# A change to a kernel

A Trainium2 kernel in raw Bass for eight cores. Each change is traced through the code before it is run; then its result is given, and at the end why.

## The inputs

From the reference program:

~~~python
D_MODEL = 1024
BATCH = 4
SEQ = 4096
DEPTH = 1
LRU_WIDTH = D_MODEL // 2
LRU_BLOCKS = 8
LRU_BLOCK_DIM = LRU_WIDTH // LRU_BLOCKS
CONV_WIDTH = 4
RG_C = 8.0
LRU_MIN_RAD = 0.9
LRU_MAX_RAD = 0.999
RET_HEADS = 8
RET_HEAD_DIM = 64
RET_WIDTH = RET_HEADS * RET_HEAD_DIM
CHUNK = 128
ROPE_BASE = 10000.0
D_FF = 4 * D_MODEL
EPS = 1e-6
IN_SPLITS = (LRU_WIDTH, LRU_WIDTH, RET_WIDTH, RET_WIDTH, RET_WIDTH, RET_WIDTH, D_MODEL, D_MODEL)
D_IN = sum(IN_SPLITS)
def setup_inputs(seed: int = 0) -> dict:
    key = jax.random.key(seed)
    ks = jax.random.split(key, 20)
    L = DEPTH
    def nrm(k, shape, fan_in):
        return jax.random.normal(k, shape, jnp.float32) * fan_in ** -0.5
    u = jax.random.uniform(ks[9], (L, LRU_WIDTH), jnp.float32)
    rad2 = u * (LRU_MAX_RAD ** 2 - LRU_MIN_RAD ** 2) + LRU_MIN_RAD ** 2
    a_real = 0.5 * jnp.log(rad2)
    lru_lambda = -jnp.log(jnp.expm1(-a_real))
    return {
        "x": jax.random.normal(ks[0], (BATCH, SEQ, D_MODEL), jnp.float32),
        "norm1_g": 1.0 + 0.05 * jax.random.normal(ks[1], (L, D_MODEL), jnp.float32),
        "w_in": nrm(ks[2], (L, D_MODEL, D_IN), D_MODEL),
        "conv_w": nrm(ks[3], (L, CONV_WIDTH, LRU_WIDTH), CONV_WIDTH),
        "conv_b": 0.02 * jax.random.normal(ks[4], (L, LRU_WIDTH), jnp.float32),
        "lru_wr": nrm(ks[5], (L, LRU_BLOCKS, LRU_BLOCK_DIM, LRU_BLOCK_DIM), LRU_BLOCK_DIM),
        "lru_br": 0.02 * jax.random.normal(ks[6], (L, LRU_BLOCKS, LRU_BLOCK_DIM), jnp.float32),
        "lru_wi": nrm(ks[7], (L, LRU_BLOCKS, LRU_BLOCK_DIM, LRU_BLOCK_DIM), LRU_BLOCK_DIM),
        "lru_bi": 0.02 * jax.random.normal(ks[8], (L, LRU_BLOCKS, LRU_BLOCK_DIM), jnp.float32),
        "lru_lambda": lru_lambda,
        "w_branch_a": nrm(ks[10], (L, LRU_WIDTH, D_MODEL), LRU_WIDTH),
        "w_branch_b": nrm(ks[11], (L, RET_WIDTH, D_MODEL), RET_WIDTH),
        "w_out": nrm(ks[12], (L, D_MODEL, D_MODEL), D_MODEL),
        "norm2_g": 1.0 + 0.05 * jax.random.normal(ks[13], (L, D_MODEL), jnp.float32),
        "w_ff1": nrm(ks[14], (L, D_MODEL, D_FF), D_MODEL),
        "w_ff2": nrm(ks[15], (L, D_FF, D_MODEL), D_FF),
        "norm_f_g": 1.0 + 0.05 * jax.random.normal(ks[16], (D_MODEL,), jnp.float32),
    }
~~~

## The kernel

This version passes the check below. Parts that the changes do not touch are left out, as marked.

~~~python
import contextlib
import math
import numpy as np
import concourse.bass as bass
import concourse.mybir as mybir
from concourse.bass_utils import run_bass_kernel_spmd
F32 = mybir.dt.float32
BF16 = mybir.dt.bfloat16
AF = mybir.ActivationFunctionType
ALU = mybir.AluOpType
AX = mybir.AxisListType
D = 1024
# ... lines 13 to 15 left out
T = 512
NST = TOK // T
NALL = 2 * NST
LAST = NALL - 1
# ... lines 20 to 25 left out
        self.sems = sems
        self.seen = {}
    def wait_ge(self, name, val):
        if self.seen.get(name, 0) < val:
            self.seen[name] = val
            self.e.wait_ge(self.sems[name], val)
def pe_walk(do):
    def stats(nm, st, *chunks):
        for c in chunks:
            do(nm, st, c)
# ... lines 36 to 56 stand in the diff
        do("k", st, 3)
        do("gate", st, 3)
# ... lines 59 to 71 stand in the diff
    do("gate", st, 1)
# ... lines 73 to 80 stand in the diff
    do("v", st, 3)
    do("tq", st, 0)
    do("ga", st, 0)
    do("ga", st, 1)
    do("sc", st, 0)
    do("ga", st, 2)
    do("ga", st, 3)
    do("tq", st, 1)
    for t in range(4):
# ... lines 90 to 117 stand in the diff
                do("n2", st, j - 1)
        if nx:
            do("xa", nx, 0)
        do("n2", st, 7)
        if nx:
            for j in range(1, 4):
                do("xa", nx, j)
# ... lines 125 to 153 left out
def build_nc():
    nc = bass.Bass("TRN2", target_bir_lowering=False)
    def din(name, shape, dt=F32):
        return nc.dram_tensor(name, list(shape), dt, kind="ExternalInput").ap()
# ... lines 158 to 164 left out
    def sb(name, shape, dt=F32):
# ... lines 166 to 168 left out
    def heads(ap):
        return ap.rearrange("p (h d) -> p h d", h=8)
# ... lines 171 to 184 left out
    v_t = [sb(f"v_t{t}", [128, T], BF16) for t in range(4)]
    kdm = [sb(f"kdm{i}", [128, T], BF16) for i in range(2)]
    sgr = [sb(f"sgr{t}", [128, T]) for t in range(4)]
    rt = [[sb(f"rt{i}", [128, T]) for i in range(2)], [sgr[2], sgr[3]]]
    xa_ext = [sb(f"xa_ext{j}", [128, T + 3]) for j in range(4)]
    rl = [sb(f"rl{i}", [128, T]) for i in range(2)]
    gg = [sb(f"gg{i}", [128, T]) for i in range(2)] + [sgr[0], sgr[1]]
    L4b = [sb(f"L4_{i}", [128, T]) for i in range(2)]
    R = sb("R", [128, 3840])
    Rb = R.bitcast(BF16)
    def deep(i):
        return hidf[:, i * T:(i + 1) * T]
# ... lines 197 to 207 left out
    kvt = R[:, 0:T].rearrange("p (j n) -> p j n", j=4)
    tmp2 = R[:, T:2 * T]
    sqr = R[:, 2 * T:3 * T]
# ... lines 211 to 213 left out
    scT = [Rb[:, (10 + 2 * i) * T:(12 + 2 * i) * T].rearrange("p (a j n) -> p a j n", a=2, j=4) for i in range(2)]
# ... lines 215 to 222 stand in the diff
    stbf = [sb(f"stbf{i}", [128, 4, 128], BF16) for i in range(2)]
# ... lines 224 to 244 left out
    PB = [nc.alloc_psum_tensor(f"psP{i}", [128, 512], F32).ap() for i in range(2)]
    FB = [nc.alloc_psum_tensor(f"psF{i}", [128, 512], F32).ap() for i in range(2)]
# ... lines 247 to 254 left out
    for kind, st, i in walk:
        if kind in ("n1", "n2", "nf"):
# ... lines 257 to 259 left out
    for st in range(NALL):
        if st <= NST:
            h_no["n1", st] = len(h_no)
        if st >= NST:
            if st < LAST:
# ... lines 265 to 267 left out
    for st in range(NALL):
# ... lines 269 to 275 stand in the diff
            rope_no[nm, st, t] = len(rope_no)
    def ropes_upto(st):
        return 4 * st + 4 if st < NST else 4 * NST + 8 * (st - NST) + 8
# ... lines 279 to 285 stand in the diff
        held[bank] = u
# ... lines 287 to 294 stand in the diff
        elif kind in ("gate", "sc"):
            fill("X", (kind, st, i))
            fill("Y", (kind, st, i))
        elif kind in ("pa", "pb"):
# ... lines 299 to 304 stand in the diff
        n, c = 4 * st + i, 4 * m + i
        if nm in ("q", "k"):
            return "d_rope", rope_no[u] + 1
        if nm == "v":
            return "a_v", n + 1
        if nm == "gr":
            return "d_gr", c + 1
        if nm == "xa":
# ... lines 313 to 318 stand in the diff
            return "d_kv", st + 1
# ... lines 320 to 323 left out
        if nm == "gate":
# ... lines 325 to 331 left out
        if nm in ("pa", "pb", "wo", "f2"):
# ... lines 333 to 338 left out
        return (tile, BLK[kind] + (i // 4 if kind in ("sa", "sb", "pa", "pb", "wo", "f1", "f2") else 0))
    def finished(kind, st, i):
        m = st - NST
        if kind in ("sa", "sb", "pa", "pb", "wo"):
# ... lines 343 to 350 left out
    for pos, (kind, st, i) in enumerate(walk):
        if kind in BLK:
# ... lines 353 to 360 left out
    for key in w_order:
        if key not in w_place:
            s = min(range(4), key=lambda s: w_end[in_slot[s]][0])
            w_loads.append((key[1], s, in_slot[s], w_end[in_slot[s]][1]))
# ... lines 365 to 371 stand in the diff
        part = "a" if c < 4 else "b" if c < 8 else "c"
        if st > NST + 1:
            return "l_ya" if c < 4 else "l_yb", 16 * (st - NST - 1)
        return f"l_x{part}{st % 2}", 16 * (st // 2 + 1)
# ... lines 376 to 382 stand in the diff
             + ["l_xa0", "l_xa1", "l_xb0", "l_xb1", "l_xc0", "l_xc1", "l_ya", "l_yb", "l_ca", "l_cb", "l_cs", "s_oa", "s_ob"]
             + [f"l_w{i}" for i in range(4)] + [f"l_i{i}" for i in range(4)] + [f"l_c{b}" for b in range(30)])
    stack = contextlib.ExitStack()
    with stack:
        sems = {n: stack.enter_context(nc.semaphore(n)) for n in names}
        block = stack.enter_context(nc.Block())
        @block.sync
        def _(sync):
            q = Queue(sync, sems)
            def load_x(st):
                b = st % 2
                if st >= 2:
                    q.wait_ge("a_sq", stat_no["n1", st - 2, 7] + 1)
                    q.wait_ge("d_h", 8 * h_no["n1", st - 2] + 8)
                sync.dma_start(out=xbuf[b][:, 0:4 * T], in_=x_d[st][:, 0:4 * T]).then_inc(sems[f"l_xa{b}"], 16)
                sync.dma_start(out=xbuf[b][:, 4 * T:8 * T],
                               in_=x_d[st][:, 4 * T:8 * T]).then_inc(sems[f"l_xb{b}"], 16)
# ... lines 400 to 433 left out
        def _(pe):
# ... lines 435 to 439 left out
            def bank(b, u):
                if prior[b, u] is not None:
# ... lines 442 to 450 stand in the diff
                    q.wait_ge("d_one", 1)
# ... lines 452 to 455 left out
            def by_channel(nm, st, i):
# ... lines 457 to 462 left out
                ins.then_inc(sems["pe_" + nm], 1)
            def by_token(nm, st, t):
# ... lines 465 to 470 left out
                ins.then_inc(sems["pe_" + nm], 1)
            def gate(st, j):
# ... lines 473 to 481 left out
            def kv_prefix(st):
                q.wait_ge("p_kdc", 4 * st + 4)
                q.wait_ge("a_v", 4 * st + 4)
# ... lines 485 to 539 left out
            def branch(nm, st, j):
                wab = weights(nm, st, j).rearrange("p (s c n) -> p s c n", s=2, c=4)
                cols = slice((j % 4) * 128, (j % 4 + 1) * 128)
                if nm == "pa":
                    q.wait_ge("p_ya", 4 * (st - NST) + 4)
                else:
                    q.wait_ge("a_yb", 4 * (st - NST) + 4)
# ... lines 547 to 550 left out
                ins.then_inc(sems["pe_" + nm], 1)
            def w_out(st, j):
                w3 = v3(weights("wo", st, j), 8)
                out = two(("wo", st, j))
                for c in range(8):
                    q.wait_ge("p_m", 8 * (st - NST) + c + 1)
# ... lines 557 to 567 left out
            def ffn2(st, z):
                w3 = v3(weights("f2", st, z), 32)
# ... lines 570 to 576 stand in the diff
                if part == 3:
                    ins.then_inc(sems["pe_f2"], 1)
            def do(kind, st, i):
                if kind in ("n1", "n2", "nf"):
                    stat(kind, st, i)
                elif kind in ("xa", "ga", "sa", "sb"):
# ... lines 583 to 607 left out
        def _(a):
            q = Queue(a, sems)
            held_set = [""]
            def tables(*names):
                if held_set[0] not in names:
                    held_set[0] = names[0]
                    a.preload_act_table_set(names[0])
            EXP, SQRT, LN, GELU = ("exp_and_others", "sqrt_and_others", "natural_log_exp_and_others",
                                   "gelu_apprx_tanh_and_others")
            def square(nm, st, c):
                k = stat_no[nm, st, c]
                if nm == "n1":
                    q.wait_ge(*x_in(st, c))
                else:
                    q.wait_ge("d_wo" if nm == "n2" else "d_f2", 8 * (st - NST) + c + 1)
                if k >= 3:
                    q.wait_ge("pe_st", k - 2)
                a.activation(out=sqb[:, k % 3, :], in_=xT[st % 2][:, c, :], func=AF.Square).then_inc(sems["a_sq"], 1)
            def norm(nm, st):
# ... lines 627 to 638 left out
                a.activation(out=rstd[w], in_=SB_, func=AF.Ln, bias=epsc, scale=1.0).then_inc(sems["a_ln"], 1)
                q.wait_ge("a_ln", i + 1)
                a.activation(out=rstd[w], in_=rstd[w], func=AF.Exp, scale=-0.5).then_inc(sems["a_rs"], 1)
            def xa(st, j):
                n = 4 * st + j
                q.wait_ge("pe_xa", n + 1)
# ... lines 645 to 657 stand in the diff
                if n == 0:
# ... lines 659 to 668 left out
                a.activation(out=lru(L2d, L22, st, j), in_=GX, func=AF.Tanh, bias=hbr[:, j:j + 1],
                             scale=0.5).then_inc(sems["a_tr"], 1)
# ... lines 671 to 674 left out
                elif j >= 2:
                    q.wait_ge("p_ya", 4 * m + j - 1)
                else:
                    q.wait_ge("pe_o", 4 * m)
                a.activation(out=lru(L3d, L32, st, j), in_=GY, func=AF.Tanh, bias=hbi[:, j:j + 1],
                             scale=0.5).then_inc(sems["a_ti"], 1)
            def decays(st, j):
                n = 4 * st + j
                L2, L4 = lru(L2d, L22, st, j), lru(L4d, L4b, st, j)
                q.wait_ge("a_tr", n + 1)
                if st > NST:
                    q.wait_ge("d_sc", n - 1)
                elif st > 0:
                    q.wait_ge("d_sc", n - 3)
                tables(EXP, LN)
                a.activation(out=L4, in_=L2, func=AF.Exp, bias=n4sp[:, j:j + 1],
                             scale=n4sp[:, j:j + 1]).then_inc(sems["a_a"], 1)
                a.activation(out=L2, in_=L2, func=AF.Exp, bias=n8sp[:, j:j + 1],
                             scale=n8sp[:, j:j + 1]).then_inc(sems["a_a2"], 1)
            def factor(st, j):
                n = 4 * st + j
                L2 = lru(L2d, L22, st, j)
                q.wait_ge("a_a2", n + 1)
                tables(SQRT)
                a.activation(out=L2, in_=L2, func=AF.Sqrt, bias=sixt, scale=-1.0 / 16.0).then_inc(sems["a_mu"], 1)
            def gelu(st, j):
                m = st - NST
                q.wait_ge("pe_ga", 4 * m + j + 1)
                if m > 0:
                    q.wait_ge("p_ya", 4 * m)
# ... lines 705 to 711 stand in the diff
                q.wait_ge("pe_gr", 4 * m + t + 1)
                q.wait_ge("p_rope", ropes_upto(st))
                if m > 0:
                    q.wait_ge("p_yb", 4 * m)
# ... lines 716 to 722 stand in the diff
                q.wait_ge("pe_tq", c + 1)
                if c >= 1:
                    q.wait_ge("pe_sc", c)
                if st > NST:
                    q.wait_ge("p_ya", 4 * (st - NST) + 4)
                a.copy(out=qTs, in_=pT[:, 0:4, :]).then_inc(sems["a_qt"], 1)
                a.copy(out=kTs, in_=pT[:, 4:8, :]).then_inc(sems["a_kt"], 1)
            def ret_square(st, t):
                c = 4 * (st - NST) + t
# ... lines 732 to 738 stand in the diff
                    q.wait_ge("pe_o", c - 1)
                a.copy(out=stbf[c % 2], in_=st32).then_inc(sems["a_stb"], 1)
            def ret_norm(st, t):
                c = 4 * (st - NST) + t
                q.wait_ge("d_rd", c + 1)
                tables(LN)
                a.activation(out=ssq, in_=ssq, func=AF.Ln, bias=epsc, scale=1.0 / 64.0).then_inc(sems["a_l2"], 1)
                q.wait_ge("a_l2", c + 1)
                a.activation(out=ssq, in_=ssq, func=AF.Exp, bias=lnq, scale=-0.5).then_inc(sems["a_e2"], 1)
            def ret_out(st, t):
                q.wait_ge("pe_ty", 4 * (st - NST) + t + 1)
# ... lines 750 to 771 stand in the diff
                part = slice(half * 4 * T, (half + 1) * 4 * T)
                a.dma_start(out=out_d[m][:, part],
                            in_=xbuf[st % 2][:, part]).then_inc(sems["s_ob" if half else "s_oa"], 16)
# ... lines 775 to 793 stand in the diff
                value(st, 2)
# ... lines 795 to 819 stand in the diff
                qk(st, 0)
                for j in range(4):
                    gelu(st, j)
# ... lines 823 to 865 stand in the diff
                nx = st + 1 if st < LAST else None
                for c in range(8):
                    square("n2", st, c)
                if nx:
                    xa(nx, 0)
# ... lines 871 to 912 left out
            a.activation(out=nsp, in_=lam, func=AF.Exp, scale=-1.0).then_inc(sems["a_sp"], 1)
            q.wait_ge("a_sp", 1)
            q.wait_ge("d_one", 5)
            a.activation(out=nsp, in_=nsp, func=AF.Ln, bias=onec, scale=1.0).then_inc(sems["a_sp"], 1)
# ... lines 917 to 930 left out
        def _(v):
            q = Queue(v, sems)
            def apply_h(nm, st, c):
# ... lines 934 to 947 left out
            def apply_out(st, c):
                q.wait_ge("a_rs", norm_no["nf", st] + 1)
                x = xT[st % 2][:, c, :]
                v.scalar_tensor_tensor(out=x, in0=x, scalar=gf[:, c:c + 1], in1=rstd[0], op0=ALU.mult,
                                       op1=ALU.mult).then_inc(sems["d_xf"], 1)
            def conv(st, j):
                n, xc = 4 * st + j, lru(xc4, xc2, st, j)
                q.wait_ge("a_xa", n + 1)
# ... lines 956 to 964 left out
                v.tensor_scalar(out=xc, in0=xa_ext[j][:, 0:T], scalar1=convw[:, j, 0:1], scalar2=convb[:, j:j + 1],
                                op0=ALU.mult, op1=ALU.add).then_inc(sems["d_cv"], 1)
                for k in range(1, 4):
                    q.wait_ge("d_cv", 4 * n + k)
                    v.scalar_tensor_tensor(out=xc, in0=xa_ext[j][:, k:k + T], scalar=convw[:, j, k:k + 1], in1=xc,
                                           op0=ALU.mult, op1=ALU.add).then_inc(sems["d_cv"], 1)
            def gated(st, j):
                L3 = lru(L3d, L32, st, j)
                q.wait_ge("a_ti", 4 * st + j + 1)
                v.scalar_tensor_tensor(out=L3, in0=L3, scalar=1.0, in1=lru(xc4, xc2, st, j), op0=ALU.add,
                                       op1=ALU.mult).then_inc(sems["d_u"], 1)
            def scan(st, j):
                n, L3 = 4 * st + j, lru(L3d, L32, st, j)
                q.wait_ge("p_um", n + 1)
                q.wait_ge("a_a", n + 1)
                if st > 0:
                    q.wait_ge("p_hs", n - 3)
                if st == NST:
                    q.wait_ge("d_flag", 1)
                v.tensor_tensor_scan(out=L3, data0=lru(L4d, L4b, st, j), data1=L3, initial=hstate[:, j:j + 1],
                                     op0=ALU.mult, op1=ALU.add).then_inc(sems["d_sc"], 1)
            def rope(nm, st, t):
# ... lines 987 to 993 stand in the diff
                q.wait_ge("pe_" + nm, 4 * (st if nm == "k" else st - NST) + t + 1)
# ... lines 995 to 999 left out
                v.tensor_tensor(out=heads(r1), in0=P3, in1=cs, op=ALU.mult).then_inc(sems["d_r1"], 1)
                v.tensor_tensor(out=heads(r2)[:, :, 0:32], in0=P3[:, :, 32:64], in1=s_lo,
                                op=ALU.mult).then_inc(sems["d_r1"], 1)
                v.tensor_tensor(out=heads(r2)[:, :, 32:64], in0=P3[:, :, 0:32], in1=s_hi,
                                op=ALU.mult).then_inc(sems["d_rope"], 1)
            def state_add(i, u):
                q.wait_ge("pe_kv", i + 1)
# ... lines 1007 to 1013 stand in the diff
# ... lines 1014 to 1019 left out
                v.tensor_tensor(out=st32, in0=st32, in1=kvt, op=ALU.add).then_inc(sems["d_st"], 1)
# ... lines 1021 to 1027 stand in the diff
                q.wait_ge("l_cb", 16)
                q.wait_ge("a_kt", c + 1)
                if st > NST:
                    q.wait_ge("p_ya", 4 * (st - NST) + 4)
# ... lines 1032 to 1040 left out
            def ret_sum(st, t):
                q.wait_ge("a_s2", 4 * (st - NST) + t + 1)
                v.tensor_reduce(out=ssq, in_=heads(sqr), op=ALU.add, axis=AX.X).then_inc(sems["d_rd"], 1)
            def ret_scale(st, t):
                c = 4 * (st - NST) + t
# ... lines 1046 to 1057 stand in the diff
                                       op1=ALU.mult).then_inc(sems["d_" + nm], 1)
# ... lines 1059 to 1107 stand in the diff
                decayed_scores(st, 0)
# ... lines 1109 to 1119 left out
            def merge(st):
# ... lines 1121 to 1134 stand in the diff
                        apply_h("n1", nx, j)
            def ffn(st):
                nx = st + 1 if st < LAST else None
                for c in range(8):
                    apply_h("n2", st, c)
# ... lines 1140 to 1220 left out
        def _(p):
            q = Queue(p, sems)
            def load_x(st):
                b = st % 2
                q.wait_ge("s_oa", 16 * (st - 2 - NST + 1))
                p.dma_start(out=xbuf[b][:, 0:4 * T], in_=x_d[st][:, 0:4 * T]).then_inc(sems["l_ya"], 16)
                q.wait_ge("s_ob", 16 * (st - 2 - NST + 1))
                q.wait_ge("d_rope", ropes_upto(st - 2))
                p.dma_start(out=xbuf[b][:, 4 * T:XW], in_=x_d[st][:, 4 * T:XW]).then_inc(sems["l_yb"], 16)
            def conv_bf16(st, j):
# ... lines 1231 to 1242 left out
            def gated_in(st, j):
                n, L3 = 4 * st + j, lru(L3d, L32, st, j)
                q.wait_ge("d_u", n + 1)
                q.wait_ge("a_mu", n + 1)
                p.tensor_tensor(out=L3, in0=L3, in1=lru(L2d, L22, st, j), op=ALU.mult).then_inc(sems["p_um"], 1)
            def carry(st, j):
                q.wait_ge("d_sc", 4 * st + j + 1)
                p.tensor_copy(out=hstate[:, j:j + 1],
                              in_=lru(L3d, L32, st, j)[:, T - 1:T]).then_inc(sems["p_hs"], 1)
            def lru_out(st, j):
# ... lines 1253 to 1257 left out
                p.tensor_tensor(out=yaT[:, j, :], in0=gg[j], in1=lru(L3d, L32, st, j),
                                op=ALU.mult).then_inc(sems["p_ya"], 1)
            def rope(nm, st, t):
                i = rope_no[nm, st, t]
                r1, r2 = rt[i % 2]
                q.wait_ge("d_rope", i + 1)
                if st == NST and nm == "q":
                    q.wait_ge("pe_kv", NST)
                if st > NST:
                    q.wait_ge("pe_tq", 4 * (st - NST))
                if st > 0 and nm == "k":
                    q.wait_ge("p_kdc", 4 * (st - 1) + t + 1)
                p.tensor_tensor(out=(q_r if nm == "q" else k_r)[t], in0=r1, in1=r2,
                                op=ALU.add).then_inc(sems["p_rope"], 1)
# ... lines 1272 to 1284 left out
            def state_decay(st, t):
                c = 4 * (st - NST) + t
                q.wait_ge("d_st", NST + c)
                q.wait_ge("a_stb", c + 1)
                p.tensor_tensor(out=st32, in0=st32, in1=cdec.unsqueeze(2).broadcast_to([128, 4, 128]),
                                op=ALU.mult).then_inc(sems["p_st"], 1)
            def ret_gate(st, t):
# ... lines 1292 to 1296 left out
                p.tensor_tensor(out=ybt, in0=tmp2, in1=sgr[t], op=ALU.mult).then_inc(sems["p_yb"], 1)
            def merge_sum(st, j):
# ... lines 1299 to 1305 stand in the diff
                if u == 0:
                    q.wait_ge("pe_wo", 8 * (st - NST) + 8)
                    q.wait_ge("p_m", 8 * (st - NST) + 8)
                    q.wait_ge("p_ya", 4)
                p.tensor_tensor(out=hid[:, u, :], in0=rl[u % 2], in1=rl[u % 2], op=ALU.mult).then_inc(sems["p_hid"], 1)
            def prefix(st):
                conv_bf16(st, 0)
                rope("k", st, 0)
# ... lines 1314 to 1316 left out
                cast(3)
                conv_bf16(st, 1)
# ... lines 1319 to 1350 stand in the diff
                    carry(st, j)
                    lru_out(st, j)
                for t in range(4):
                    state_decay(st, t)
                    ret_gate(st, t)
# ... lines 1356 to 1365 stand in the diff
                nx = st + 1 if st < LAST else None
                for u in range(32):
                    hidden(st, u)
                    if st == NST and u in (0, 4, 8, 11, 14, 18, 22, 26):
                        cast(1)
# ... lines 1371 to 1406 left out
            def cast(count):
                for _i in range(count):
                    b = casts.pop(0)
                    p.dma_start(out=scr[b], in_=wblk[b]).then_inc(sems[f"l_c{b}"], 16)
# ... lines 1411 to 1508 left out
~~~

## The check

Each version is built for the chip and then run in the instruction-level simulator with its race detector on. The run must end, and the outputs must be finite and agree with the reference within bounds. A version can fail by a data race, a semaphore race, a deadlock, NaN or inf, wrong values, a read of memory that it has not written, or a refusal by the build. The simulator fills memory that was never written with NaN and refuses most reads of bytes that still belong to an earlier tile. The race detector takes semaphore waits and drains, with what follows from them, as order. Queue order serves between TensorE's matmuls and transposes, except in the row-tile case below; on another engine it does not order a compute instruction's write after an earlier compute instruction's read, whatever the distance. It also counts as data races, when nothing orders them, two engines on one PSUM bank and 32-partition quadrant, reads included; two matmuls from different row tiles of one tiling mode into one bank and quadrant; and two Pool instructions in which different Q7 cores both read or both write the same 16 partitions, the cores being counted from each operand's start partition. A wait on an engine's compute instruction covers its earlier compute instructions. Most reads of SBUF or PSUM bytes last written under another tensor's name are refused, padding included.

## Change 1, to the kernel above

~~~diff
--- before.py
+++ after.py
@@ -36,21 +36,20 @@
     stats("n1", 0, *range(8))
     for st in range(NST):
         do("xa", st, 0)
+        do("xa", st, 1)
         if st > 0:
             do("kvp", st - 1, 0)
         do("k", st, 0)
-        do("xa", st, 1)
         do("v", st, 0)
-        stats("n1", st + 1, 0, 1)
         do("xa", st, 2)
-        stats("n1", st + 1, 2, 3)
+        do("xa", st, 3)
         do("k", st, 1)
-        stats("n1", st + 1, 4, 5)
-        do("xa", st, 3)
+        stats("n1", st + 1, 0, 1, 2)
+        do("v", st, 1)
+        stats("n1", st + 1, 3, 4, 5)
+        do("k", st, 2)
         stats("n1", st + 1, 6, 7)
-        do("v", st, 1)
         do("gate", st, 0)
-        do("k", st, 2)
         do("gate", st, 1)
         do("v", st, 2)
         do("gate", st, 2)
@@ -59,13 +58,13 @@
         do("v", st, 3)
     st = NST
     do("xa", st, 0)
+    do("xa", st, 1)
     do("kvp", st - 1, 0)
     do("k", st, 0)
-    do("xa", st, 1)
     do("xa", st, 2)
-    do("k", st, 1)
     do("xa", st, 3)
     do("q", st, 0)
+    do("k", st, 1)
     do("v", st, 0)
     do("gate", st, 0)
     do("q", st, 1)
@@ -73,8 +72,8 @@
     do("v", st, 1)
     do("gate", st, 2)
     do("k", st, 2)
+    do("gate", st, 3)
     do("q", st, 2)
-    do("gate", st, 3)
     do("v", st, 2)
     do("k", st, 3)
     do("q", st, 3)
@@ -90,28 +89,44 @@
         do("gr", st, t)
     do("sc", st, 1)
     do("okv", st, 0)
+    do("sa", st, 0)
     do("tq", st, 2)
+    do("sa", st, 1)
     do("ty", st, 0)
     do("sc", st, 2)
+    do("sa", st, 2)
     do("okv", st, 1)
+    do("sa", st, 3)
     do("tq", st, 3)
+    do("sa", st, 4)
     do("ty", st, 1)
     do("sc", st, 3)
+    do("sa", st, 5)
     do("okv", st, 2)
+    do("sa", st, 6)
     do("ty", st, 2)
+    do("sa", st, 7)
     do("okv", st, 3)
+    do("sb", st, 0)
+    do("sb", st, 1)
     do("ty", st, 3)
+    do("sb", st, 2)
     for st in range(NST, NALL):
         nx = st + 1 if st < LAST else None
+        if st > NST:
+            for j in range(8):
+                do("sa", st, j)
+                if j == 0:
+                    do("nf", st - 1, 7)
+            for j in range(3):
+                do("sb", st, j)
         for j in range(8):
-            do("sa", st, j)
-            if j == 0 and st > NST:
-                do("nf", st - 1, 7)
-            do("sb", st, j)
             do("pa", st, j)
             do("pb", st, j)
-            if nx and j >= 5:
-                stats("n1", nx, *((0, 1, 2, 3), (4, 5), (6, 7))[j - 5])
+            if j < 5:
+                do("sb", st, j + 3)
+            if nx and j >= 4:
+                stats("n1", nx, 2 * j - 8, 2 * j - 7)
         for j in range(8):
             do("wo", st, j)
             if j >= 1:
@@ -215,8 +230,8 @@
     ybt = Rb[:, 14 * T:15 * T]
     stage = R[:, 0:1664]
     mT = hid[:, 0:8, :]
-    siga = [deep(4 + i) for i in range(2)]
-    sigb = [deep(6 + i) for i in range(2)]
+    siga = [deep(i) for i in (14, 15, 4, 5, 6, 7, 12, 13)]
+    sigb = [deep(i) for i in (8, 9, 10, 11)]
     kdp = q_r
     ssq = sb("ssq", [128, 8])
     st32 = sb("st32", [128, 4, 128])
@@ -269,7 +284,7 @@
         if st < NST:
             order = [("k", t) for t in range(4)]
         elif st == NST:
-            order = [("k", 0), ("k", 1), ("q", 0), ("q", 1), ("k", 2), ("q", 2), ("k", 3), ("q", 3)]
+            order = [(nm, t) for t in range(4) for nm in ("k", "q")]
         else:
             order = [("q", t) for t in range(4)] + [("k", t) for t in range(4)]
         for nm, t in order:
@@ -279,7 +294,7 @@
     bank_no = {}
     prior = {}
     held = {}
-    turns = {"P": 0, "F": 0}
+    turns = {"P": 0, "F": 0, "all": 0}
     def fill(bank, u):
         bank_no[u] = bank
         prior[bank, u] = held.get(bank)
@@ -287,8 +302,12 @@
     for kind, st, i in walk:
         if kind in ("q", "k", "v", "gr", "xa", "ga", "kvp", "sa", "sb", "okv"):
             for nm in (("o", "kv") if kind == "okv" else (kind,)):
-                fill(("P", turns["P"] % 2), (nm, st, i))
-                turns["P"] += 1
+                if st < NST or st == NST and (kind != "sb" or i < 3):
+                    fill((("P", 0), ("F", 0), ("P", 1), ("F", 1))[turns["all"] % 4], (nm, st, i))
+                    turns["all"] += 1
+                else:
+                    fill(("P", turns["P"] % 2), (nm, st, i))
+                    turns["P"] += 1
         elif kind in ("wo", "f1") or kind == "f2" and i % 4 == 0:
             fill(("F", turns["F"] % 2), (kind, st, i if kind != "f2" else i // 4))
             turns["F"] += 1
@@ -299,6 +318,9 @@
             fill("X" if kind == "pa" else "Y", (kind, st, i))
         elif kind in ("tq", "ty"):
             fill("T", (kind, st, i))
+    def psum(u):
+        b = bank_no[u]
+        return (PB if b[0] == "P" else FB)[b[1]]
     def evicted(bank, u):
         nm, st, i = u
         m = st - NST
@@ -313,6 +335,8 @@
             return "a_xa", n + 1
         if nm == "ga":
             return "a_gg", c + 1
+        if m == 0 and (nm == "sa" or nm == "sb" and i < 3):
+            return "a_raw", i + 1 if nm == "sa" else 8 + i + 1
         if nm in ("sa", "sb"):
             return "a_" + nm, 8 * m + i + 1
         if nm == "kvp":
@@ -365,7 +389,7 @@
             w_uses[s] += 1
             w_place[key] = (s, "l_w%d" % s, 16 * w_uses[s])
             in_slot[s] = key
-    CAST_REST = [2, 1, 5, 10, 6, 8, 11, 7, 9] + list(range(12, 30))
+    CAST_REST = [2, 1, 5, 6, 7, 8, 10, 9, 11] + list(range(12, 30))
     def h1(st):
         return H[st % 2] if st < NST else H[0]
     def x_in(st, c):
@@ -376,7 +400,7 @@
     names = (["pe_st", "pe_q", "pe_k", "pe_v", "pe_xa", "pe_ga", "pe_gr", "pe_gtr", "pe_gti", "pe_tq", "pe_sc",
               "pe_o", "pe_kv", "pe_ty", "pe_sa", "pe_sb", "pe_pa", "pe_pb", "pe_wo", "pe_f1", "pe_f2"]
              + ["a_sq", "a_ln", "a_rs", "a_xa", "a_gg", "a_v", "a_gr", "a_tr", "a_ti", "a_a", "a_a2", "a_mu",
-                "a_qt", "a_kt", "a_s2", "a_l2", "a_e2", "a_stb", "a_yb", "a_sa", "a_sb", "a_rl", "a_sp"]
+                "a_qt", "a_kt", "a_s2", "a_l2", "a_e2", "a_stb", "a_yb", "a_sa", "a_sb", "a_raw", "a_rl", "a_sp"]
              + ["d_one", "d_zero", "d_par", "d_h", "d_xf", "d_cv", "d_u", "d_sc", "d_flag", "d_r1", "d_rope", "d_gr",
                 "d_qd", "d_sct", "d_kv", "d_st", "d_rd", "d_t2", "d_pa", "d_pb", "d_wo", "d_f2"]
              + ["p_cst", "p_h", "p_xcb", "p_um", "p_hs", "p_ya", "p_rope", "p_kdc", "p_st", "p_yb", "p_m", "p_hid"]
@@ -442,9 +466,8 @@
                     name, val = evicted(b, prior[b, u])
                     q.wait_ge(name, val)
             def two(u):
-                b = bank_no[u]
-                bank(b, u)
-                return (PB if b[0] == "P" else FB)[b[1]]
+                bank(bank_no[u], u)
+                return psum(u)
             def stat(nm, st, c):
                 i, k = norm_no[nm, st], stat_no[nm, st, c]
                 if k == 0:
@@ -570,7 +593,7 @@
                 j, part = z // 4, z % 4
                 if part == 0:
                     two(("f2", st, j))
-                out = FB[bank_no["f2", st, j][1]]
+                out = psum(("f2", st, j))
                 for f in range(8 * part, 8 * part + 8):
                     q.wait_ge("p_hid", 32 * (st - NST) + f + 1)
                     ins = pe.matmul(out, lhsT=w3[:, f, :], rhs=hid[:, f, :], start=(f == 0), stop=(f == 31))
@@ -645,13 +668,13 @@
                 if st > 0:
                     q.wait_ge("d_cv", 4 * (n - 4) + 4)
                     q.wait_ge("p_h", n - 3)
-                a.copy(out=xa_ext[j][:, 3:T + 3], in_=PB[bank_no["xa", st, j][1]]).then_inc(sems["a_xa"], 1)
+                a.copy(out=xa_ext[j][:, 3:T + 3], in_=psum(("xa", st, j))).then_inc(sems["a_xa"], 1)
             def value(st, t):
                 n = 4 * st + t
                 q.wait_ge("pe_v", n + 1)
                 if st > 0:
                     q.wait_ge("pe_kv", st if st <= NST else NST + 4 * (st - 1 - NST) + t + 1)
-                a.copy(out=v_t[t], in_=PB[bank_no["v", st, t][1]]).then_inc(sems["a_v"], 1)
+                a.copy(out=v_t[t], in_=psum(("v", st, t))).then_inc(sems["a_v"], 1)
             def gates(st, j):
                 n, m = 4 * st + j, st - NST
                 q.wait_ge("pe_gtr", n + 1)
@@ -705,7 +728,7 @@
                     if j >= 2:
                         q.wait_ge("p_yb", 4 * m)
                 tables(GELU)
-                a.activation(out=gg[j], in_=PB[bank_no["ga", st, j][1]],
+                a.activation(out=gg[j], in_=psum(("ga", st, j)),
                              func=AF.Gelu_apprx_tanh).then_inc(sems["a_gg"], 1)
             def gr_tanh(st, t):
                 m = st - NST
@@ -716,7 +739,7 @@
                 if t < 2:
                     q.wait_ge("p_ya", 4 * m + 2 + t + 1)
                 tables(EXP, GELU)
-                a.activation(out=sgr[t], in_=PB[bank_no["gr", st, t][1]], func=AF.Tanh,
+                a.activation(out=sgr[t], in_=psum(("gr", st, t)), func=AF.Tanh,
                              scale=0.5).then_inc(sems["a_gr"], 1)
             def qk(st, t):
                 c = 4 * (st - NST) + t
@@ -732,7 +755,7 @@
                 q.wait_ge("pe_o", c + 1)
                 if c >= 1:
                     q.wait_ge("d_rd", c)
-                a.activation(out=sqr, in_=PB[bank_no["o", st, t][1]], func=AF.Square).then_inc(sems["a_s2"], 1)
+                a.activation(out=sqr, in_=psum(("o", st, t)), func=AF.Square).then_inc(sems["a_s2"], 1)
             def state_bf16(c):
                 q.wait_ge("d_st", NST + c)
                 if c >= 2:
@@ -750,22 +773,31 @@
                 if st > NST:
                     q.wait_ge("pe_pb", 8 * (st - NST))
                 a.copy(out=ybT[:, :, t * 128:(t + 1) * 128], in_=pT[:, 0:4, :]).then_inc(sems["a_yb"], 1)
+            def gate_place(nm, st, j):
+                if st == NST and (nm == "sa" or j < 3):
+                    q.wait_ge("p_ya", 4)
+                if nm == "sb" and j >= 4:
+                    q.wait_ge("p_m", 8 * (st - NST) + j - 3)
+                return siga[j] if nm == "sa" else sigb[j % 4]
+            def raw_gate(nm, st, j):
+                q.wait_ge("pe_" + nm, j + 1)
+                a.copy(out=gate_place(nm, st, j), in_=psum((nm, st, j))).then_inc(sems["a_raw"], 1)
+            def tanh_in_place(nm, st, j):
+                q.wait_ge("a_raw", j + 1 if nm == "sa" else 8 + j + 1)
+                g = gate_place(nm, st, j)
+                tables(EXP, GELU)
+                a.activation(out=g, in_=g, func=AF.Tanh, scale=0.5).then_inc(sems["a_" + nm], 1)
             def merge_gate(nm, st, j):
-                n = 8 * (st - NST) + j
-                q.wait_ge("pe_" + nm, n + 1)
-                if j < 2:
-                    q.wait_ge("p_ya", 4 * (st - NST) + 4)
-                if n >= 2:
-                    q.wait_ge("p_m", n - 1)
+                q.wait_ge("pe_" + nm, 8 * (st - NST) + j + 1)
+                g = gate_place(nm, st, j)
                 tables(EXP, GELU)
-                a.activation(out=(siga if nm == "sa" else sigb)[j % 2], in_=PB[bank_no[nm, st, j][1]], func=AF.Tanh,
-                             scale=0.5).then_inc(sems["a_" + nm], 1)
+                a.activation(out=g, in_=psum((nm, st, j)), func=AF.Tanh, scale=0.5).then_inc(sems["a_" + nm], 1)
             def relu(st, u):
                 n = 32 * (st - NST) + u
                 q.wait_ge("pe_f1", n + 1)
                 if n >= 2:
                     q.wait_ge("p_hid", n - 1)
-                a.activation(out=rl[u % 2], in_=FB[bank_no["f1", st, u][1]], func=AF.Relu).then_inc(sems["a_rl"], 1)
+                a.activation(out=rl[u % 2], in_=psum(("f1", st, u)), func=AF.Relu).then_inc(sems["a_rl"], 1)
             def store(st, half):
                 m = st - NST
                 q.wait_ge("d_xf", 8 * m + 4 * half + 4)
@@ -775,19 +807,30 @@
             def prefix(st):
                 nx = st + 1
                 xa(st, 0)
+                if st > 0:
+                    decays(st - 1, 0)
+                xa(st, 1)
+                if st > 0:
+                    decays(st - 1, 1)
+                value(st, 0)
                 square("n1", nx, 0)
+                if st > 0:
+                    decays(st - 1, 2)
+                xa(st, 2)
                 square("n1", nx, 1)
-                xa(st, 1)
+                if st > 0:
+                    decays(st - 1, 3)
                 square("n1", nx, 2)
-                value(st, 0)
+                if st > 0:
+                    for j in range(4):
+                        factor(st - 1, j)
+                xa(st, 3)
                 square("n1", nx, 3)
-                xa(st, 2)
                 square("n1", nx, 4)
                 square("n1", nx, 5)
-                xa(st, 3)
+                value(st, 1)
                 square("n1", nx, 6)
                 square("n1", nx, 7)
-                value(st, 1)
                 norm("n1", nx)
                 gates(st, 0)
                 gates(st, 1)
@@ -795,25 +838,27 @@
                 gates(st, 2)
                 gates(st, 3)
                 value(st, 3)
+            def first_main(st):
+                xa(st, 0)
+                decays(st - 1, 0)
+                decays(st - 1, 1)
+                xa(st, 1)
+                decays(st - 1, 2)
+                decays(st - 1, 3)
+                xa(st, 2)
                 for j in range(4):
-                    decays(st, j)
-                for j in range(4):
-                    factor(st, j)
-            def first_main(st):
-                for j in range(4):
-                    xa(st, j)
+                    factor(st - 1, j)
+                xa(st, 3)
                 state_bf16(0)
                 value(st, 0)
                 gates(st, 0)
                 gates(st, 1)
                 value(st, 1)
                 gates(st, 2)
-                decays(st, 0)
-                decays(st, 1)
                 gates(st, 3)
                 value(st, 2)
-                decays(st, 2)
-                decays(st, 3)
+                for j in range(4):
+                    decays(st, j)
                 value(st, 3)
                 for j in range(4):
                     factor(st, j)
@@ -823,43 +868,58 @@
                 qk(st, 1)
                 for t in range(4):
                     gr_tanh(st, t)
-                for t in range(4):
-                    ret_square(st, t)
-                    state_bf16(t + 1)
-                    ret_norm(st, t)
-                    if t < 2:
-                        qk(st, t + 2)
-                    ret_out(st, t)
+                ret_square(st, 0)
+                state_bf16(1)
+                ret_norm(st, 0)
+                raw_gate("sa", st, 0)
+                qk(st, 2)
+                raw_gate("sa", st, 1)
+                ret_out(st, 0)
+                raw_gate("sa", st, 2)
+                ret_square(st, 1)
+                state_bf16(2)
+                ret_norm(st, 1)
+                raw_gate("sa", st, 3)
+                qk(st, 3)
+                raw_gate("sa", st, 4)
+                ret_out(st, 1)
+                raw_gate("sa", st, 5)
+                ret_square(st, 2)
+                state_bf16(3)
+                ret_norm(st, 2)
+                raw_gate("sa", st, 6)
+                ret_out(st, 2)
+                raw_gate("sa", st, 7)
+                ret_square(st, 3)
+                state_bf16(4)
+                ret_norm(st, 3)
+                raw_gate("sb", st, 0)
+                raw_gate("sb", st, 1)
+                ret_out(st, 3)
+                raw_gate("sb", st, 2)
             def merge(st):
                 pv = st - 1 if st > NST else None
                 nx = st + 1 if st < LAST else None
                 if pv:
                     square("nf", pv, 7)
                     norm("nf", pv)
-                for j in range(5):
-                    merge_gate("sa", st, j)
-                    merge_gate("sb", st, j)
-                    if pv and j in (1, 2):
-                        store(pv, j - 1)
-                merge_gate("sa", st, 5)
-                if nx:
-                    square("n1", nx, 0)
-                merge_gate("sb", st, 5)
-                if nx:
-                    square("n1", nx, 1)
-                    square("n1", nx, 2)
-                    square("n1", nx, 3)
-                merge_gate("sa", st, 6)
-                if nx:
-                    square("n1", nx, 4)
-                merge_gate("sb", st, 6)
-                if nx:
-                    square("n1", nx, 5)
-                merge_gate("sa", st, 7)
+                    for j in range(8):
+                        merge_gate("sa", st, j)
+                        if j in (5, 7):
+                            store(pv, 0 if j == 5 else 1)
+                    for j in range(3):
+                        merge_gate("sb", st, j)
+                for j in range(8):
+                    if not pv:
+                        tanh_in_place("sa", st, j)
+                        if j < 3:
+                            tanh_in_place("sb", st, j)
+                    if j < 5:
+                        merge_gate("sb", st, j + 3)
+                    if nx and j >= 2:
+                        square("n1", nx, j - 2)
                 if nx:
                     square("n1", nx, 6)
-                merge_gate("sb", st, 7)
-                if nx:
                     square("n1", nx, 7)
                     norm("n1", nx)
             def ffn(st):
@@ -987,7 +1047,7 @@
                 u = (nm, st, t)
                 i = rope_no[u]
                 r1, r2 = rt[i % 2]
-                P3 = heads(PB[bank_no[u][1]])
+                P3 = heads(psum(u))
                 cs = cos_s[st % 2][:, t, :].unsqueeze(1).broadcast_to([128, 8, 64])
                 s_lo = sin_s[st % 2][:, t, 0:32].unsqueeze(1).broadcast_to([128, 8, 32])
                 s_hi = sin_s[st % 2][:, t, 32:64].unsqueeze(1).broadcast_to([128, 8, 32])
@@ -1007,7 +1067,7 @@
                 q.wait_ge("p_cst", 4)
                 if i >= NST + 4:
                     q.wait_ge("p_ya", 4 * ((i - NST) // 4) + 4)
-                v.tensor_tensor(out=kvt, in0=PB[bank_no[u][1]].rearrange("p (j n) -> p j n", j=4),
+                v.tensor_tensor(out=kvt, in0=psum(u).rearrange("p (j n) -> p j n", j=4),
                                 in1=maskbd.rearrange("p (j n) -> p j n", j=4),
                                 op=ALU.mult).then_inc(sems["d_kv"], 1)
                 q.wait_ge("d_kv", i + 1)
@@ -1021,7 +1081,7 @@
             def silu(st, t):
                 c = 4 * (st - NST) + t
                 q.wait_ge("a_gr", c + 1)
-                v.scalar_tensor_tensor(out=sgr[t], in0=sgr[t], scalar=1.0, in1=PB[bank_no["gr", st, t][1]],
+                v.scalar_tensor_tensor(out=sgr[t], in0=sgr[t], scalar=1.0, in1=psum(("gr", st, t)),
                                        op0=ALU.add, op1=ALU.mult).then_inc(sems["d_gr"], 1)
             def decayed_q(st, t):
                 c = 4 * (st - NST) + t
@@ -1046,12 +1106,12 @@
                 q.wait_ge("a_e2", c + 1)
                 if c >= 1:
                     q.wait_ge("p_yb", c)
-                v.tensor_tensor(out=heads(tmp2), in0=heads(PB[bank_no["o", st, t][1]]),
+                v.tensor_tensor(out=heads(tmp2), in0=heads(psum(("o", st, t))),
                                 in1=ssq.unsqueeze(2).broadcast_to([128, 8, 64]),
                                 op=ALU.mult).then_inc(sems["d_t2"], 1)
             def gated_branch(nm, st, j):
                 n = 8 * (st - NST) + j
-                s = (siga if nm == "pa" else sigb)[j % 2]
+                s = siga[j] if nm == "pa" else sigb[j % 4]
                 q.wait_ge("pe_" + nm, n + 1)
                 q.wait_ge("a_sa" if nm == "pa" else "a_sb", n + 1)
                 v.scalar_tensor_tensor(out=s, in0=s, scalar=1.0, in1=GX if nm == "pa" else GY, op0=ALU.add,
@@ -1059,49 +1119,49 @@
             def residual(nm, st, j):
                 q.wait_ge("pe_" + nm, 8 * (st - NST) + j + 1)
                 x = xT[st % 2][:, j, :]
-                v.tensor_tensor(out=x, in0=FB[bank_no[nm, st, j][1]], in1=x, op=ALU.add).then_inc(sems["d_" + nm], 1)
+                v.tensor_tensor(out=x, in0=psum((nm, st, j)), in1=x, op=ALU.add).then_inc(sems["d_" + nm], 1)
             def prefix(st):
                 conv(st, 0)
-                if st > 0:
-                    state_add(st - 1, ("kvp", st - 1, 0))
                 rope("k", st, 0)
                 conv(st, 1)
                 conv(st, 2)
                 rope("k", st, 1)
                 conv(st, 3)
-                for c in range(4):
+                if st > 0:
+                    state_add(st - 1, ("kvp", st - 1, 0))
+                    for j in range(4):
+                        scan(st - 1, j)
+                for c in range(8):
                     apply_h("n1", st + 1, c)
                 rope("k", st, 2)
                 gated(st, 0)
                 gated(st, 1)
-                for c in range(4, 8):
-                    apply_h("n1", st + 1, c)
                 rope("k", st, 3)
                 gated(st, 2)
                 gated(st, 3)
+            def first_main(st):
+                conv(st, 0)
+                rope("k", st, 0)
+                conv(st, 1)
+                conv(st, 2)
+                state_add(st - 1, ("kvp", st - 1, 0))
+                rope("q", st, 0)
+                conv(st, 3)
+                rope("k", st, 1)
                 for j in range(4):
-                    scan(st, j)
-            def first_main(st):
+                    scan(st - 1, j)
+                rope("q", st, 1)
+                gated(st, 0)
+                gated(st, 1)
+                rope("k", st, 2)
+                gated(st, 2)
+                rope("q", st, 2)
+                gated(st, 3)
+                rope("k", st, 3)
                 q.wait_ge("p_hs", 4 * NST)
                 v.tensor_scalar(out=hstate, in0=hstate, scalar1=flag, scalar2=None,
                                 op0=ALU.mult).then_inc(sems["d_flag"], 1)
-                conv(st, 0)
-                state_add(st - 1, ("kvp", st - 1, 0))
-                rope("k", st, 0)
-                conv(st, 1)
-                conv(st, 2)
-                rope("k", st, 1)
-                conv(st, 3)
-                rope("q", st, 0)
-                gated(st, 0)
-                rope("q", st, 1)
-                gated(st, 1)
-                rope("k", st, 2)
-                rope("q", st, 2)
-                gated(st, 2)
-                rope("k", st, 3)
                 rope("q", st, 3)
-                gated(st, 3)
                 for j in range(4):
                     scan(st, j)
                 decayed_q(st, 0)
@@ -1121,14 +1181,11 @@
                 pv = st - 1 if st > NST else None
                 nx = st + 1 if st < LAST else None
                 if pv:
-                    for c in range(4):
+                    for c in range(8):
                         apply_out(pv, c)
                 for j in range(8):
                     gated_branch("pa", st, j)
                     gated_branch("pb", st, j)
-                    if pv and j == 0:
-                        for c in range(4, 8):
-                            apply_out(pv, c)
                 for j in range(8):
                     residual("wo", st, j)
                     if nx:
@@ -1299,7 +1356,7 @@
                 n = 8 * (st - NST) + j
                 q.wait_ge("d_pa", n + 1)
                 q.wait_ge("d_pb", n + 1)
-                p.tensor_tensor(out=mT[:, j, :], in0=siga[j % 2], in1=sigb[j % 2],
+                p.tensor_tensor(out=mT[:, j, :], in0=siga[j], in1=sigb[j % 4],
                                 op=ALU.add).then_inc(sems["p_m"], 1)
             def hidden(st, u):
                 q.wait_ge("a_rl", 32 * (st - NST) + u + 1)
@@ -1319,32 +1376,42 @@
                 conv_bf16(st, 2)
                 rope("k", st, 1)
                 decayed_k(st, 1)
+                if st > 0:
+                    gated_in(st - 1, 0)
+                    gated_in(st - 1, 1)
                 conv_bf16(st, 3)
+                if st > 0:
+                    gated_in(st - 1, 2)
+                    gated_in(st - 1, 3)
+                    for j in range(4):
+                        carry(st - 1, j)
                 rope("k", st, 2)
                 decayed_k(st, 2)
                 rope("k", st, 3)
                 decayed_k(st, 3)
-                for j in range(4):
-                    gated_in(st, j)
-                for j in range(4):
-                    carry(st, j)
             def first_main(st):
                 conv_bf16(st, 0)
                 rope("k", st, 0)
+                cast(2)
                 conv_bf16(st, 1)
                 conv_bf16(st, 2)
+                rope("q", st, 0)
+                gated_in(st - 1, 0)
+                gated_in(st - 1, 1)
+                conv_bf16(st, 3)
                 rope("k", st, 1)
-                conv_bf16(st, 3)
-                cast(2)
-                rope("q", st, 0)
+                gated_in(st - 1, 2)
+                gated_in(st - 1, 3)
+                for j in range(4):
+                    carry(st - 1, j)
                 rope("q", st, 1)
                 rope("k", st, 2)
                 rope("q", st, 2)
                 rope("k", st, 3)
                 rope("q", st, 3)
+                cast(2)
                 for j in range(4):
                     gated_in(st, j)
-                cast(2)
                 decayed_k(st, 0)
                 decayed_k(st, 1)
                 for j in range(4):
@@ -1356,10 +1423,10 @@
                     if t < 2:
                         decayed_k(st, t + 2)
             def merge(st):
+                if NST < st < LAST:
+                    load_x(st + 1)
                 for j in range(8):
                     merge_sum(st, j)
-                    if j == 2 and NST < st < LAST:
-                        load_x(st + 1)
                     if st == NST and j in (0, 3, 6):
                         cast(1)
             def ffn(st):
~~~

### Trace

1. The hunks, in order.
- `pe_walk`, prefix and `st = NST`: reorders xa, kvp, k, v, q, gate and stats.
- `pe_walk`, main: "sa" 0..7 and "sb" 0..2 move before the merge at NST; in later merges they come ahead of pa/pb. The remaining sb follow pa/pb, three ahead.
- `siga` goes to eight `deep` slots (14, 15, 4..7, 12, 13), `sigb` to four (8..11).
- Rope order at NST becomes k, q per t.
- `fill`: a four-bank rotation P0, F0, P1, F1 (`turns["all"]`) through NST; `psum(u)` chooses PB or FB.
- `evicted`: raw sa/sb at m == 0 go through the new semaphore `a_raw`.
- `CAST_REST` is permuted.
- ACT: `PB[...]` becomes `psum(...)`; new `gate_place`, `raw_gate`, `tanh_in_place`; `decays` and `factor` of st-1 move into step st; the merge is reordered.
- Vector: `state_add` and scans of st-1 move after `conv(st, 3)` in the prefix; `first_main` and `merge` reordered; `s` indexed by j and j % 4.
- Pool: `gated_in` and `carry` of st-1 move into step st; casts and `load_x` move.

2. Bank rotation in the prefix. Eight cores share 4 × 4096 tokens, 2048 each, so with `T = 512` a share is four supertiles. TOK's line is left out, but the code has separate prefix steps, and `if st > 0` inside them is meaningful only with NST of at least 2.
At st = 0 the fills are four xa, four k and four v: twelve turns. Gates go to X and Y. So st = 1 begins at turn 12, bank P0.
Following the new walk at st = 1: xa0 P0 (12), xa1 F0 (13), kvp P1 (14), k0 F1 (15), v0 P0 (16), xa2 F0 (17), xa3 P1 (18).
So xa3 of step 1 takes the bank that kvp(0) held. At any prefix st the distance from kvp to xa3 is four turns (kvp, k0, v0, xa2, then xa3), so the offset between steps does not matter.

3. Who frees that bank? `evicted` for kvp is `return "d_kv", st + 1`, with the unit's own st, which is 0: PE must see `d_kv` at 1 before xa3 of step 1. The wait is made by `bank`: `name, val = evicted(b, prior[b, u])`, `q.wait_ge(name, val)`. `d_kv` is incremented only inside `state_add`, by the multiply that reads `psum(u)` into `kvt`.

4. Where does Vector issue `state_add(0, ("kvp", 0, 0))`? The new prefix on Vector at st = 1 reads `conv(st, 0)`, `rope("k", st, 0)`, `conv(st, 1)`, `conv(st, 2)`, `rope("k", st, 1)`, `conv(st, 3)`, then `state_add(st - 1, ...)`. Two instructions ahead of it are at issue.
- `rope("k", 1, 1)` waits `q.wait_ge("pe_" + nm, 4 * (st ...) + t + 1)`, which is pe_k >= 6. PE issues k1 after xa3 in the new walk (`do("xa", st, 3)`, then `do("k", st, 1)`).
- `conv(1, 3)` waits `q.wait_ge("a_xa", n + 1)` with n = 7, so a_xa >= 8. ACT's `xa(1, 3)` waits `q.wait_ge("pe_xa", n + 1)`, pe_xa >= 8, which is xa3's own increment on PE.

5. Can the cycle be broken? PE waits at xa3 of step 1 for d_kv >= 1. Vector waits at `rope("k", 1, 1)` for pe_k >= 6. The Trainium skill gives Vector's queue as strict FIFO, so `state_add` cannot pass the rope. PE's reorder window only pulls weight loads ahead, with matmuls starting in program order, so k1 cannot pass xa3. No other instruction adds to d_kv.
The body of `by_channel` is left out, so its bank call is not printed. A bank wait for xa is implied by `two`, `bank` and `evicted`, which carries an "xa" case. Without that call xa3 would overwrite kvp's P1 before anything reads it, which would be a fault of another kind.
In the passing code `state_add` followed `conv(st, 0)` directly, ahead of any instruction that depended on a later user of kvp's bank, so no loop existed. The finding here is a cycle PE xa3 → Vector state_add → Vector rope k1 → PE k1 → PE xa3.

6. Is anything before st = 1 stuck or racy? At st = 0 there is no kvp. The order xa0 P0, xa1 F0, k0 P1, v0 F1, xa2 P0 (after a_xa 1), xa3 F0 (after a_xa 2), k1 P1 (after k0's d_rope 1) closes: of PE, Vector's rope k0 needs only pe_k 1, and ACT's xa0, xa1 and value 0 are early. v1 takes F1 after a_v 1. ACT's deferred `decays` are guarded by `if st > 0`. Step 0 has no fault in the printed lines.

7. First main step, for the same loop. At NST the fills run xa0, xa1, kvp, k0, xa2, xa3, q0. kvp's bank goes next to q0. Vector issues `state_add` after `conv(st, 2)` and before `rope("q", st, 0)`; xa2 lies before q0 on PE, so this place closes. Only the prefix has the loop, since v0 there adds one fill between kvp and xa3.

8. Deferred lru chain. `decays(st-1, j)` waits a_tr and `d_sc` n-3, which the scans issued in the preceding step meet. `gated_in(st-1)` waits d_u (preceding step) and a_mu (ACT's `factor(st-1)`). Counts run in n order on each engine. The waits in `gates` that protect L2 and L3 are left out, so nothing is claimed there.

9. `raw_gate` and the merge. a_raw runs sa 1..8 and sb 9..11, matching `evicted`. Slots wait on `p_ya` 4 at NST, and `p_m` at j - 3 covers reuse of sigb.
The order of `a_sb`, though, is a question. At NST the merge issues tanh sb0, `merge_gate("sb", st, 3)`, tanh sb1, sb4, tanh sb2, sb5. So a_sb reaches 2 at sb3, while `gated_branch("pb", st, 1)` waits `n + 1` = 2 and then reads and writes `sigb[1]`. Its earlier wait for a_sa 2 covers ACT only up to tanh sa1, which ACT issues before tanh sb1. Nothing orders Vector's access against `tanh_in_place("sb", st, 1)`. This is a data race, and pb 2 (a_sb >= 3, while tanh sb2 is the fifth) is another. It sits in the merge of step NST, long after step 1.

10. Remaining places. For st > NST, siga and sigb overlay old hid bytes; `merge_gate` waits pe_sa or pe_sb, which follow f2 of st-1 on PE, whose matmuls complete in program order. mT covers deep 0..3 and meets no gate slot. ACT copies and tanh from PSUM into SBUF are legal operands.

11. Weighing. Two faults stand: the wait cycle at prefix step 1, certain on every schedule, and the unordered sigb access in the first merge. The first stops PE and Vector before the merge can be reached. The forecast is a deadlock: PE holds at xa3 of step 1 for d_kv, which Vector can only raise after k1, queued behind xa3.

Verdict before the run: it deadlocks (chance of passing: 2 in 100).

### Result

The version deadlocked.

~~~text
DeadlockException: Deadlock detected!
simulate(): machine quiescent with 5 timeline(s) still parked — deadlock:
  Core 0: DVE waits for PE, PE waits for DVE.
  Core 0: DVE is stuck at I-8643 (EventSemaphore, just before kernel.py:1060): pe_k (Sem102) is 5 and must be >= 6. PE I-608 (Matmult, kernel.py:492) would add 1, but comes 17 instructions after I-591, where PE is stuck; 26 more instructions would add to it.
  Core 0: PE is stuck at I-591 (EventSemaphore, just before kernel.py:485): d_kv (Sem159) is 0 and must be >= 1. DVE I-8660 (TensorTensor, kernel.py:1070) would add 1, but comes 17 instructions after I-8643, where DVE is stuck; 19 more instructions would add to it.
  Core 0: PL is stuck at I-10123 (EventSemaphore, just before kernel.py:1327): d_rope (Sem155) is 5 and must be >= 6. DVE I-8647 (TensorTensor, kernel.py:1063) would add 1, but comes 4 instructions after I-8643, where DVE is stuck; 42 more instructions would add to it.
  Core 0: ACT is stuck at I-6795 (EventSemaphore, just before kernel.py:671): pe_xa (Sem104) is 7 and must be >= 8. PE I-599 (Matmult, kernel.py:485) would add 1, but comes 8 instructions after I-591, where PE is stuck; 24 more instructions would add to it.
  Core 0: SP is stuck at I-65 (EventSemaphore, just before kernel.py:421): a_sq (Sem121) is 19 and must be >= 24. ACT I-6800 (Activation, kernel.py:648) would add 1, but comes 5 instructions after I-6795, where ACT is stuck; 108 more instructions would add to it.
~~~

## Trying a fix

Steps 4 and 5 found it: DVE holds at pe_k 5 of 6, PE at d_kv 0 of 1 before xa3. state_add must precede rope k1; after conv(st, 2) matches first_main. Step 9's a_sb order needs tanh sb0, sb1, sb2 ahead of sb3.

~~~diff
--- before.py
+++ after.py
@@ -913,6 +913,7 @@
                     if not pv:
                         tanh_in_place("sa", st, j)
-                        if j < 3:
-                            tanh_in_place("sb", st, j)
+                        if j == 0:
+                            for i in range(3):
+                                tanh_in_place("sb", st, i)
                     if j < 5:
                         merge_gate("sb", st, j + 3)
@@ -1126,8 +1127,9 @@
                 conv(st, 1)
                 conv(st, 2)
+                if st > 0:
+                    state_add(st - 1, ("kvp", st - 1, 0))
                 rope("k", st, 1)
                 conv(st, 3)
                 if st > 0:
-                    state_add(st - 1, ("kvp", st - 1, 0))
                     for j in range(4):
                         scan(st - 1, j)
~~~

conv(st, 2) needs only xa2, which PE issues before xa3, so state_add raises d_kv and frees kvp's bank in time. In the first merge a_sb now counts sb0 to sb7 in order; sb4 still waits only for p_m 1, fed by tanh sa0 and sb0. No count total or buffer changes. The remaining risk is in left-out waits of gates, conv and weight loads under the deferred chain, which the deadlock may have hidden. Chance of passing: 77 in 100.

The patched version passed the check.

The patched version builds, and its run ends without a race report and with values in bounds; the patched version was not run on a chip. The patch cures both faults and keeps the bank rotation and deferred scans. It puts sb3 behind two more tanhs in the first merge. That `conv(st, 2)` "needs only xa2" guesses at its left-out waits, and sb4 does not wait "only for p_m 1": `merge_gate` also waits for pe_sb. No hunk was tested alone.

## Why change 1 failed

A bank's release must not stand behind the refill that waits for it: matmuls start in program order and Vector's queue is strict FIFO by the Trainium skill, so a chip would hang too. Before the change `state_add` followed `conv(st, 0)`, ahead of any wait on a later user of kvp's bank. The second fault has its own rule: a wait for a count of the gate's own semaphore covers that gate only if the gate's increment is sure to be among the first so many. Here the wait for a_sb 2 must cover sb1, whose tanh was the third to count; sb3, the second to count, was covered by its wait for 4.

The trace in hindsight. Steps 2 to 5 decided it: the bank distance of four, then the rope's wait behind xa3. The message confirms the bank wait in the unprinted `by_channel`, which step 5 had inferred, and a second prefix step, inferred in step 2 because TOK's line is left out. Step 5's "No other instruction adds to d_kv" is too wide: the message counts 19 more, but they are later calls of `state_add` on the same queue, so none can free PE.

Step 7 gives a wrong reason: "since v0 there adds one fill between kvp and xa3". The count is right, since xa3 is four fills after kvp in the prefix and three at NST. Without v0 there, though, kvp's bank would go to k1, on which the rope ahead of `state_add` waits, and the loop would remain. The main step is free because `state_add` stands there ahead of `rope("q", st, 0)`, `conv(st, 3)` and `rope("k", st, 1)`, so the step's conclusion stands.

Step 9's race was never reached by the failing version, and no run tried that order with the deadlock gone, so the runs do not settle it. The arithmetic holds: a_sb reaches 2 at sb3 before tanh sb1. The patched version issues all three sb tanhs before sb3, so it lacks that fault.

To carry over. When a rotation of PSUM banks is widened and the evacuating instruction is moved later on its queue, list the next user of that bank and check that no wait ahead of the evacuation depends on that user or on matmuls behind it.
